# A change to a kernel

A Trainium2 kernel in raw Bass. Each change is traced through the code before it is run; then its result is given, and at the end why.

## The inputs

From the reference program:

~~~python
D_MODEL = 1024
BATCH = 1
SEQ = 256
DEPTH = 2
DEC_BATCH = 8
DEC_SEQ = 1
PAST_LEN = 1024
PAGE_SIZE = 128
N_A_LAYERS = DEPTH // 2
N_B_LAYERS = DEPTH - N_A_LAYERS
D_PLE = 256
D_FF = 2816
EPS = 1e-6
SSM_EXPAND = 2
D_INNER = SSM_EXPAND * D_MODEL
SSM_HEAD_DIM = 64
SSM_HEADS = D_INNER // SSM_HEAD_DIM
SSM_GROUPS = 8
HEADS_PER_GROUP = SSM_HEADS // SSM_GROUPS
D_STATE = 128
CONV_W = 4
CONV_DIM = D_INNER + 2 * SSM_GROUPS * D_STATE
SSD_CHUNK = 128
ATT_HEAD_DIM = 64
ATT_HEADS = D_MODEL // ATT_HEAD_DIM
ATT_KV_HEADS = 4
ATT_GROUP = ATT_HEADS // ATT_KV_HEADS
WINDOW = 128
Q_BLOCK = 128
ROPE_THETA = 10000.0
kernel_name = "yoco_mamba2_swa_sink_macaron_decoder_step"
F32 = jnp.float32
~~~

The reference program's inputs, by name, type and shape:

~~~text
x_prompt: float32 [1, 256, 1024]
x_sample: float32 [8, 1, 1024]
state_ssm: float32 [1, 8, 32, 64, 128]
state_conv: float32 [1, 8, 3, 4096]
cache_k: float32 [8, 128, 4, 64]
cache_v: float32 [8, 128, 4, 64]
p_prompt: float32 [2, 1, 256, 256]
p_sample: float32 [2, 8, 1, 256]
ffn1_norm: float32 [2, 1024]
ffn1_wi: float32 [2, 1024, 5632]
ffn1_wo: float32 [2, 2816, 1024]
mix_norm: float32 [2, 1024]
ffn2_norm: float32 [2, 1024]
ffn2_wi: float32 [2, 1024, 5632]
ffn2_wo: float32 [2, 2816, 1024]
ple_norm: float32 [2, 1024]
ple_gate: float32 [2, 1024, 1024]
ple_proj: float32 [2, 256, 1024]
ssm_in: float32 [1, 1024, 6176]
ssm_conv_w: float32 [1, 4, 4096]
ssm_conv_b: float32 [1, 4096]
ssm_dt_bias: float32 [1, 32]
ssm_a_log: float32 [1, 32]
ssm_d: float32 [1, 32]
ssm_norm: float32 [1, 2048]
ssm_out: float32 [1, 2048, 1024]
kv_norm: float32 [1024]
w_kv: float32 [1024, 512]
k_norm: float32 [64]
w_q: float32 [1, 1024, 1024]
q_norm: float32 [1, 64]
attn_sinks: float32 [1, 16]
w_o: float32 [1, 1024, 1024]
~~~

## The kernel

This version passes the check below. Parts that the changes do not touch are left out, as marked.

~~~python
from contextlib import ExitStack
import numpy as np
import concourse.bass as bass
from concourse import mybir
F32 = mybir.dt.float32
F32R = mybir.dt.float32r
ACT = mybir.ActivationFunctionType
ALU = mybir.AluOpType
AX = mybir.AxisListType
P = 128
D = 1024
KT = D // P
T = 256
SEQS = 8
N = T + SEQS
FT = 2816 // P
EPS = 1e-6
HEADS = 32
XT = 16
G = 8
CT = 32
WINDOW = 128
AH = 16
# ... lines 24 to 31 stand in the diff
    U0[_name] = sum(n for _, n in STAGES[:len(U0)])
A0, _a = {}, 0
for _name, _n in STAGES:
    A0[_name] = _a
    if not (_name[:3] in ("f1o", "f2o") or _name in ("sout", "o")):
# ... lines 37 to 43 stand in the diff
C_IND, C_SEL = C_MASK + 384, C_MASK + 388
NC_ = C_SEL + G
G_F1, G_MIX, G_F2, G_PLE, G_KV = 0, 16, 32, 48, 64
V_CW, V_CB, V_D, V_NG, V_ALOG, V_DTB, V_KN, V_QN, V_SINKD, V_SINK = 72, 200, 232, 248, 264, 265, 266, 267, 268, 269
NV = 269 + AH
# ... lines 49 to 55 left out
def trunk_kernel(nc, weights, xT, pT, cst, vec, convst, ssm0, kcT, vc_in, ck, cv,
                 y_out, ssm_p, conv_p, kv_p, ssm_s, conv_s, k_old, v_old, kv_new):
    dtx_rows = nc.dram_tensor("dtx_rows", (SEQS, XT * P), F32, kind="Internal").ap()
    with ExitStack() as ctx:
        def sb(name, shape, dt=F32):
            return ctx.enter_context(nc.sbuf_tensor(name, shape, dt))
        def sem(name):
            return ctx.enter_context(nc.semaphore(name))
        raw = sb("raw", [P, RING, UNIT])
# ... lines 65 to 67 left out
        xh = sb("xh", [P, KT, N], F32R)
        xl = sb("xl", [P, KT, N], F32R)
        sq = sb("sq", [P, KT * N])
        with nc.sbuf_tensor("h0", [P, 4, XT * P], F32) as h0buf_:
            h0buf = [h0buf_[:, b, :] for b in range(4)]
# ... lines 73 to 78 stand in the diff
        gu = sb("gu", [P, 4, N])
        rstd = sb("rstd", [P, N])
        cs = sb("cs", [P, NC_])
        vs = sb("vs", [P, NV])
# ... lines 83 to 85 left out
        bank = [ctx.enter_context(nc.psum_tensor(f"bank{b}", [P, 512], F32)) for b in range(8)]
        ident, tri, ones = cs[:, C_ID:C_ID + P], cs[:, C_TRI:C_TRI + P], cs[:, C_ONE:C_ONE + P]
        blk, rot = cs[:, C_BLK:C_BLK + P], cs[:, C_ROT:C_ROT + P]
        cosT, sinT, mask = cs[:, C_COS:C_COS + N], cs[:, C_SIN:C_SIN + N], cs[:, C_MASK:C_MASK + 384]
        sq3 = sq[:, :].rearrange("p (k n) -> p k n", k=KT)
        raw_landed = [sem(f"raw_landed{s}") for s in range(RING)]
        hi_ready = sem("hi_ready")
        lo_ready = sem("lo_ready")
        unit_used = sem("unit_used")
        a_free = sem("a_free")
        b_done = sem("b_done")
        b_free = sem("b_free")
        xh_ready = sem("xh_ready")
        xl_ready = sem("xl_ready")
        sq_ready = sem("sq_ready")
        sums_done = sem("sums_done")
        var_ready = sem("var_ready")
        std_ready = sem("std_ready")
        silu_done = sem("silu_done")
# ... lines 105 to 110 stand in the diff
        pl_ready = sem("pl_ready")
        pj_done = sem("pj_done")
        sig_done = sem("sig_done")
        dve_step = sem("dve_step")
# ... lines 115 to 117 left out
        x_final = sem("x_final")
# ... lines 119 to 158 left out
        kvh_ready = sem("kvh_ready")
        kvl_ready = sem("kvl_ready")
# ... lines 161 to 166 left out
        roped = sem("roped")
        v_tr = sem("v_tr")
        v_tok = sem("v_tok")
# ... lines 170 to 214 left out
        late = xact[:, 16:32, :].rearrange("p k n -> p (k n)")
        lateA, lateB = late[:, 0:2048], late[:, 2048:4096]
        Dm = [sq[:, 512 * b:512 * b + 512] for b in range(2)]
        xdt = [sq[:, 1024 + 256 * b:1280 + 256 * b] for b in range(2)]
        xte = [sq[:, 1536 + 256 * b:1792 + 256 * b] for b in range(2)]
        guf = gu[:, :, :].rearrange("p k n -> p (k n)")
# ... lines 221 to 227 stand in the diff
        kc = xf[:, 14 * N:14 * N + 2048].rearrange("p (k s w) -> p k s w", k=2, s=SEQS)
        vc = xf[:, 22 * N:22 * N + 2048].rearrange("p (s n) -> p s n", s=SEQS)
# ... lines 230 to 236 stand in the diff
        dm = small[:, 976:984]
        def link(eng, step, count, ins):
            count[0] += 1
            ins.then_inc(step, 1)
# ... lines 241 to 252 stand in the diff
                    sp.dma_start(raw[:, s, :], weights[bass.ds(i * RING + s, 1)].rearrange("u p n -> p (u n)")).then_inc(raw_landed[s], 16)
            for u in range(NU // RING * RING, NU):
                sp.wait_ge(lo_ready, u - RING + 1)
                sp.dma_start(raw[:, u % RING, :], weights[u]).then_inc(raw_landed[u % RING], 16)
            for m in range(KT):
                sp.wait_ge(x_final, KT + m + 1)
# ... lines 259 to 261 left out
        def _(pe):
            pe.sem_inc(unit_used, RING)
            def split_products(out, w, tile, rh, rl, start, stop):
                c = slice(tile * P, tile * P + P)
                pe.matmul(out, whi[:, w, c], rh, start=start, stop=False)
                pe.matmul(out, whi[:, w, c], rl, start=False, stop=False)
                return pe.matmul(out, wlo[:, w, c], rh, start=False, stop=stop)
            def unit_a(stage, i, j, b_wait=None, x_wait=False, rh=xh, rl=xl, kv_wait=False, banks=4):
                u, _, s = unit(U0[stage], i, j)
                out = bank[(A0[stage] + j) % banks]
                pe.wait_ge(lo_ready, u + 1)
                pe.wait_ge(a_free, A0[stage] + j + 4 * i + 5 - banks)
                if b_wait is not None:
                    pe.wait_ge(b_free, 8 * b_wait + (A0[stage] + j) % 4 + 1)
                for k in range(KT):
                    if x_wait:
                        pe.wait_ge(xl_ready, XREADY[stage] + k + 1)
                    if kv_wait:
                        pe.wait_ge(kvl_ready, k + 1)
# ... lines 281 to 296 stand in the diff
                    unit_a(stage, 0, j, x_wait=(j == 0))
                    if j == 1:
                        sums(stage, b_wait)
            def head_sum_(n_):
                pe.wait_ge(head_sq, n_ + 1)
                if n_ > 0:
                    pe.wait_ge(head_var, n_)
                pe.matmul(bank[5][:, 0:N], blk, aw[:, n_ % 2, :], start=True, stop=True).then_inc(head_sum, 1)
            def head_rot(n_, tile):
                pe.wait_ge(head_n, n_ + 1)
# ... lines 307 to 347 stand in the diff
                    pe.wait_ge(lo_ready, u + 1)
# ... lines 349 to 356 stand in the diff
            def chunk_in(k):
# ... lines 358 to 361 left out
                pe.matmul(bank[4][:, 0:128], xact[:, 16 + g, r], xact[:, 24 + g, r], start=True, stop=True)
# ... lines 363 to 370 left out
            def chunk_out(k):
# ... lines 372 to 385 left out
                if c == 1:
                    mm = pe.matmul(bank[3][:, 256:512], xact[:, 24 + g, 128:256], h1, start=True, stop=True)
                mm.then_inc(ssd_part, 1)
            def add_inter(g):
                pe.wait_ge(ssd_isc, g + 1)
                for n_ in range(2):
                    mm = pe.matmul(bank[6 + g % 2][:, 256 * n_ + 128:256 * n_ + 256], isc[:, 128 * n_:128 * n_ + 128], ident,
                                   start=False, stop=True, skip_group_check=True)
                mm.then_inc(ssd_tr, 1)
            def decode_state(q):
                pe.wait_ge(h0_landed[q % 4], 16 * (q // 4 + 1))
                for j in range(XT):
                    mm = pe.matmul(bank[2][:, 8 * j + q:8 * j + q + 1], h0buf[q % 4][:, 128 * j:128 * j + 128],
                                   c_d[:, j // 2, q:q + 1], start=True, stop=True)
                mm.then_inc(h0_used, 1)
            def norm_sums(g):
                pe.wait_ge(gated_sq, g + 1)
                if g > 0:
# ... lines 404 to 410 stand in the diff
            with pe.Fori(0, 7) as i:
                for j in range(5, 9):
                    unit_a("sin", i, j)
            def z_unit(s_):
                if s_ < XT:
# ... lines 416 to 420 left out
            for c in range(2):
# ... lines 422 to 424 left out
                mm = pe.matmul(bank[2][:, 128 * c:128 * c + 128], da4[c], tri, start=True, stop=True)
# ... lines 426 to 433 left out
            for s_ in range(2, SLOTS):
# ... lines 435 to 446 left out
                if s_ == SLOTS - 2:
                    pe.wait_ge(ssd_y, G)
                    for j in range(XT):
                        mm = pe.transpose(bank[3 + j // 4][0:SEQS, 128 * (j % 4):128 * (j % 4) + 128], dtx_d[:, j, :], ident)
                    mm.then_inc(dtx_tr, 1)
            pe.wait_ge(gated_var, G)
# ... lines 453 to 486 stand in the diff
                hs = slice(64 * b, 64 * b + 64)
                for q in range(SEQS):
                    for kp in range(2):
                        c_ = 8 * q + 4 * kp
                        mm = pe.matmul(bank[4 + b][:, c_:c_ + 4], kc[hs, kp, q, :], qf[hs, 4 * kp:4 * kp + 4, T + q],
# ... lines 492 to 521 left out
            for e in range(AH):
# ... lines 523 to 526 left out
                for n_ in range(3):
                    mm = pe.transpose(bank[6][:, 128 * n_:128 * n_ + 128], sm[:, b, 128 * n_:128 * n_ + 128], ident)
# ... lines 529 to 536 left out
                pe.matmul(ob[:, 0:128], vtok[:, 0, v_], pT_[:, b, 0:128], start=True, stop=True)
                pe.matmul(ob[:, 128:256], vtok[:, 0, v_], pT_[:, b, 128:256], start=True, stop=False)
# ... lines 539 to 546 stand in the diff
            steps = [0]
            def round_unit(u, q, s):
                act.wait_ge(raw_landed[s], q * 16 + 16)
                act.wait_ge(unit_used, u + 1)
                act.activation(whi[:, s, :], raw[:, s, :], ACT.Copy).then_inc(hi_ready, 1)
            def ahead(stage, i, j):
# ... lines 553 to 574 stand in the diff
                def round_h(i, p):
                    act.wait_ge(h_ready, FT * ffn + 2 * i + p + 1)
                    dst = hh[:, p, :] if isinstance(i, int) else hh[:, bass.ds(2 * i + p, 1), :].rearrange("p a n -> p (a n)")
                    act.activation(dst, gu[:, 2 * p + 1, :], ACT.Copy).then_inc(hh_ready, 1)
                ahead(stage, 0, 0)
                ahead(stage, 0, 1)
                if stage in NORM:
                    root(stage)
                act.preload_act_table(ACT.Silu)
                silu(0, 0)
                ahead(stage, 0, 2)
                round_h(0, 0)
# ... lines 587 to 592 stand in the diff
                    ahead(stage, i, 1)
                    round_h(i, 0)
                    ahead(stage, i, 2)
# ... lines 596 to 618 stand in the diff
                act.wait_ge(head_var, n_ + 1)
# ... lines 620 to 630 stand in the diff
            act.wait_ge(dt_d_step, 2)
            act.activation(zs[0:64, 1, :], zs[0:64, 1, :], ACT.Exp).then_inc(dt_a_step, 1)
# ... lines 633 to 642 left out
            def conv_silu(i, p, tile):
                t_ = xact[:, p, 0:T] if isinstance(i, int) else xact[:, bass.ds(tile, 1), 0:T].rearrange("p a n -> p (a n)")
# ... lines 645 to 680 left out
            for s_ in range(2, SLOTS):
# ... lines 682 to 695 left out
                if s_ in NORM_AT:
# ... lines 697 to 701 left out
                    if g % 4 == 3:
                        act.wait_ge(gated_var, g + 1)
                        v_ = xact[:, 2 * g - 6:2 * g + 1:2, :]
                        act.activation(v_, v_, ACT.Sqrt).then_inc(gated_std, 1)
                        for t in range(2 * g - 6, 2 * g + 2):
                            act.wait_ge(gn_ready, t + 1)
# ... lines 708 to 748 stand in the diff
            for e in range(AH):
# ... lines 750 to 753 left out
                act.activation(es[:, 2 * b:2 * b + 2], nmx[:, 2 * b:2 * b + 2], ACT.Exp, bias=vs[:, V_SINK + e:V_SINK + e + 1]).then_inc(s_exp, 1)
            for t in range(KT):
# ... lines 756 to 769 stand in the diff
            def low_unit(u, q, s):
                dve.wait_ge(hi_ready, u + 1)
                dve.tensor_tensor(wlo[:, s, :], raw[:, s, :], whi[:, s, :].bitcast(F32), ALU.subtract).then_inc(lo_ready, 1)
            def ahead(stage, i, j):
# ... lines 774 to 786 stand in the diff
            def add_b(stage, n, scale, gain, after):
                b = BSTAGE[stage]
                for m in range(KT):
                    if m < 7:
                        dve.wait_ge(b_done, 7 * b + m + 1)
                    else:
                        dve.wait_ge(unit_used, U0[stage] + n + RING)
                    dve.scalar_tensor_tensor(out=x[:, m, :], in0=bank[m][:, 0:N], scalar=scale, in1=x[:, m, :],
                                             op0=ALU.mult, op1=ALU.add).then_inc(b_free, 1)
# ... lines 796 to 801 stand in the diff
                dve.wait_ge(std_ready, NORM[stage] + 1)
                link(dve, dve_step, steps, dve.reciprocal(rstd[:, :], rstd[:, :]))
            def take(dst, stage, j, i=0, cols=slice(0, N), signal=True, banks=4):
# ... lines 805 to 811 stand in the diff
                    take(gu[:, 2 * p + 1, :], stage, 2 * p + 1, i)
                def hidden(i, p):
                    dve.wait_ge(silu_done, FT * ffn + 2 * i + p + 1)
                    dve.wait_ge(a_free, A0[stage] + 4 * i + 2 * p + 2 + 4)
                    dve.tensor_tensor(gu[:, 2 * p + 1, :], gu[:, 2 * p, :], gu[:, 2 * p + 1, :], ALU.mult).then_inc(h_ready, 1)
                def low_h(i, p):
                    dve.wait_ge(hh_ready, HREADY[out] + 2 * i + p + 1)
                    one = (lambda a: a[:, p, :]) if isinstance(i, int) else (lambda a: a[:, bass.ds(2 * i + p, 1), :].rearrange("p a n -> p (a n)"))
                    dve.tensor_tensor(one(hl), gu[:, 2 * p + 1, :], one(hh).bitcast(F32), ALU.subtract).then_inc(hl_ready, 1)
                ahead(stage, 0, 0)
                ahead(stage, 0, 1)
                if stage in NORM:
                    row_factor(stage)
                gate(0, 0)
                up(0, 0)
                hidden(0, 0)
                gate(0, 1)
                ahead(stage, 0, 2)
                low_h(0, 0)
                up(0, 1)
# ... lines 832 to 837 stand in the diff
                    up(i, 0)
                    ahead(stage, i, 1)
                    hidden(i, 0)
                    gate(i, 1)
                    ahead(stage, i, 2)
                    low_h(i, 0)
                    up(i, 1)
# ... lines 845 to 881 stand in the diff
            def head_norm(n_, tile, gain):
                w = aw[:, n_ % 2, :]
                dve.wait_ge(head_sum, n_ + 1)
                dve.tensor_scalar(w, bank[5][:, 0:N], 1.0 / 64, EPS, ALU.mult, ALU.add).then_inc(head_var, 1)
                dve.wait_ge(head_std, n_ + 1)
                link(dve, dve_step, steps, dve.reciprocal(w, w))
                dve.scalar_tensor_tensor(out=tile, in0=tile, scalar=vs[:, gain:gain + 1], in1=w, op0=ALU.mult, op1=ALU.mult).then_inc(head_n, 1)
            def rope(n_, tile):
                dve.wait_ge(rot_done, n_ + 1)
                dve.tensor_tensor(aw[:, 2, :], bank[6][:, 0:N], sinT, ALU.mult)
                link(dve, dve_step, steps, dve.tensor_tensor(tile, tile, cosT, ALU.mult))
                dve.tensor_tensor(tile, tile, aw[:, 2, :], ALU.add).then_inc(roped, 1)
# ... lines 894 to 900 stand in the diff
            ahead_all("f1o0", FT)
            add_b("f1o0", FT, 0.5, G_MIX, "sin")
            dve.memset(xraw[:, :, 0:3], 0.0)
            dve.memset(avec[32:64, :], 1.0)
            ahead("sin", 0, 0)
            row_factor("sin")
            t_, e_, m_, r_, s_, s2_, a_ = (zs[0:64, k, :] for k in range(7))
# ... lines 908 to 911 left out
            dve.tensor_tensor(t_, bank[A0["sin"] % 4][0:64, 0:N], rstd[0:64, :], ALU.mult).then_inc(a_free, 1)
# ... lines 913 to 967 left out
            for k in (0, 32):
                ins = dve.tensor_tensor(dgl[k:k + 32], ident[k:k + 32, k:k + 32].unsqueeze(1).to_broadcast([32, SEQS, HEADS]),
# ... lines 970 to 974 left out
            for k in range(3):
                link(dve, dve_step, steps, dve.tensor_tensor(cwork, convs[:, :, k, :], cw_(k), ALU.mult))
                ins = dve.tensor_tensor(csum, csum, cwork, ALU.add)
# ... lines 978 to 999 left out
            for k in (32, 96):
                ins = dve.tensor_tensor(cum4[k:k + 32], bank[2][k:k + 32, 0:256], cum4[k:k + 32].bitcast(F32), ALU.subtract)
# ... lines 1002 to 1065 left out
            def finish(g):
                dve.wait_ge(ssd_tr, g + 1)
                for n_ in range(2):
                    xt_ = xact[:, 2 * g + n_, 0:T]
                    ins = dve.scalar_tensor_tensor(out=xt_, in0=xt_, scalar=vs[:, V_D + 2 * g + n_:V_D + 2 * g + n_ + 1],
# ... lines 1071 to 1075 left out
            for s_ in range(2, SLOTS):
# ... lines 1077 to 1106 left out
                if s_ == SLOTS - 2:
                    dve.wait_ge(dtx_tr, 1)
                    for n_ in range(4):
                        ins = dve.tensor_copy(dtxt[:, 512 * n_:512 * n_ + 512], bank[3 + n_][0:SEQS, :])
# ... lines 1111 to 1152 stand in the diff
            dve.tensor_copy(sTd[:, 0:64], bank[4][:, 0:64])
            dve.tensor_copy(sTd[:, 64:128], bank[5][:, 0:64]).then_inc(dec_d, 1)
            dve.tensor_tensor(prod.rearrange("p (a b) -> p a b", a=2)[:, 0, :].rearrange("p (s k i) -> p s k i", s=SEQS, k=2),
                              qf[:, :, T:N].rearrange("p (k i) s -> p s k i", k=2),
                              kf[:, :, T:N].rearrange("p k s -> p s k").unsqueeze(3).to_broadcast([P, SEQS, 2, 4]), ALU.mult).then_inc(dec_d, 1)
# ... lines 1158 to 1172 left out
            for b in range(2):
# ... lines 1174 to 1177 left out
                ins = dve.tensor_tensor(o32[hs, :, T:N].rearrange("p (k i) s -> p s k i", k=2), od3,
# ... lines 1179 to 1203 left out
            for t in range(KT):
                dve.wait_ge(hh_ready, HREADY["o"] + t + 1)
# ... lines 1206 to 1216 stand in the diff
            pool.dma_start(k_old, ck).then_inc(old_out, 16)
# ... lines 1218 to 1265 left out
def in_a(w):
    m = w.shape[1] // P
    return w.reshape(KT, P, m, P).transpose(2, 1, 0, 3).reshape(m, P, UNIT)
def ffn_units(wi):
    return in_a(wi).reshape(2, FT, P, UNIT).transpose(1, 0, 2, 3).reshape(2 * FT, P, UNIT)
def in_b(w):
    return w.reshape(-1, P, UNIT)
def proj_units(w):
    return w.reshape(2, P, 2, 4, P).transpose(2, 1, 3, 0, 4).reshape(2, P, UNIT)
# ... lines 1275 to 1296 left out
def kernel(**inputs):
# ... lines 1298 to 1302 left out
    weights = np.concatenate([
# ... lines 1304 to 1314 stand in the diff
    fm = lambda r: r.T.reshape(-1, P, r.shape[0]).transpose(1, 0, 2)
    xT = fm(rows(a["x_prompt"][0], a["x_sample"][:, 0]))
# ... lines 1317 to 1325 left out
    vec = np.concatenate(v, axis=1)
# ... lines 1327 to 1337 left out
    ins = {k: nc.dram_tensor(k, v_.shape, mybir.dt.from_np(v_.dtype), kind="ExternalInput").ap() for k, v_ in arrays.items()}
# ... lines 1339 to 1356 left out
~~~

## The check

Each version is built for the chip and then run in the instruction-level simulator with its race detector on. The run must end, and the outputs must be finite and agree with the reference within bounds. A version can fail by a data race, a semaphore race, a deadlock, NaN or inf, wrong values, a read of memory that it has not written, or a refusal by the build. The simulator fills memory that was never written with NaN and refuses most reads of bytes that still belong to an earlier tile.

## Change 1, to the kernel above

~~~diff
--- before.py
+++ after.py
@@ -24,8 +24,8 @@
 RING = 4
 UNIT = KT * P
 SCALE = 64 ** -0.5
-STAGES = [("f1i0", 2 * FT), ("f1o0", FT), ("sin", 49), ("sout", XT), ("f2i0", 2 * FT), ("f2o0", FT), ("pp0", 2), ("pg0", 8),
-          ("kv", 4), ("f1i1", 2 * FT), ("f1o1", FT), ("q", 8), ("o", 8), ("f2i1", 2 * FT), ("f2o1", FT), ("pp1", 2), ("pg1", 8)]
+STAGES = [("f1i0", 2 * FT), ("f1o0", FT), ("sin", 49), ("sout", XT), ("f2i0", 2 * FT), ("pp0", 2), ("f2o0", FT), ("pg0", 8),
+          ("f1i1", 2 * FT), ("kv", 4), ("f1o1", FT), ("q", 8), ("o", 8), ("f2i1", 2 * FT), ("pp1", 2), ("f2o1", FT), ("pg1", 8)]
 NU = sum(n for _, n in STAGES)
 U0 = {}
 for _name, _n in STAGES:
@@ -37,7 +37,7 @@
         _a += 4 * _n if _name[:2] == "pp" else _n
 A0["end"] = _a
 BSTAGE = {"f1o0": 0, "sout": 1, "f2o0": 2, "f1o1": 3, "o": 4, "f2o1": 5}
-NORM = {"f1i0": 0, "sin": 1, "f2i0": 2, "pg0": 3, "kv": 4, "q": 5, "f2i1": 6, "pg1": 7}
+NORM = {"f1i0": 0, "sin": 1, "f2i0": 2, "pg0": 3, "f1i1": 4, "q": 5, "f2i1": 6, "pg1": 7}
 XREADY = {"f1i0": 0, "sin": 8, "f2i0": 16, "pg0": 24, "f1i1": 32, "q": 40, "f2i1": 48, "pg1": 56}
 HREADY = {"f1o0": 0, "sout": FT, "f2o0": FT + XT, "f1o1": 2 * FT + XT, "o": 3 * FT + XT, "f2o1": 3 * FT + XT + 8}
 C_ID, C_TRI, C_ONE, C_BLK, C_ROT, C_COS, C_SIN, C_MASK = 0, 128, 256, 384, 512, 640, 640 + N, 640 + 2 * N
@@ -73,6 +73,8 @@
         hh = sb("hh", [P, FT, N], F32R)
         hl = sb("hl", [P, FT, N], F32R)
         xact = sb("xact", [P, CT, N])
+        with nc.sbuf_tensor("xh2", [P, KT, N], F32R) as xh2, nc.sbuf_tensor("xl2", [P, KT, N], F32R) as xl2:
+            pass
         zs = sb("zs", [P, XT, N])
         ph = sb("ph", [P, 2, N], F32R)
         pl = sb("pl", [P, 2, N], F32R)
@@ -105,6 +107,7 @@
         h_ready = sem("h_ready")
         hh_ready = sem("hh_ready")
         hl_ready = sem("hl_ready")
+        w_init = sem("w_init")
         init = sem("init")
         p_landed = sem("p_landed")
         ph_ready = sem("ph_ready")
@@ -221,7 +224,7 @@
         cbb = [guf[:, 256 * b:256 * b + 256] for b in range(2)]
         isc, h1 = guf[:, 512:768], guf[:, 768:1024]
         xraw = guf[:, 0:4 * 260].rearrange("p (k n) -> p k n", k=4)
-        pj = zs[:, 0:8, :]
+        pj = xact[:, 0:8, :]
         qf, kf, vf = xact[:, 0:8, :], xact[:, 8:10, :], xact[:, 10:12, :]
         xf = xact[:, :, :].rearrange("p k n -> p (k n)")
         vtok = xf[:, 12 * N:12 * N + 512].rearrange("p (c n) -> p c n", c=2)
@@ -230,7 +233,7 @@
         o32 = zs[:, 0:8, :]
         sm = zs[:, 8:11, :].rearrange("p k n -> p (k n)")[:, 0:768].rearrange("p (b n) -> p b n", b=2)
         pT_ = zs[:, 11:14, :].rearrange("p k n -> p (k n)")[:, 0:768].rearrange("p (b n) -> p b n", b=2)
-        aw = sq[:, 0:4 * N].rearrange("p (k n) -> p k n", k=4)
+        aw = gu
         mx = small[:, 0:4]; nmx = small[:, 4:8]; rs = small[:, 8:12]; es = small[:, 12:16]; rr = small[:, 16:20]
         dS = small[:, 128:128 + 129]; dP = small[:, 260:260 + 129]; sTd = small[:, 400:528]
         prod = small[:, 528:656]; dgP = small[:, 656:784]; pTd = small[:, 784:912]; od = small[:, 912:976]
@@ -241,12 +244,13 @@
             eng.wait_ge(step, count[0])
         @block.sync
         def _(sp):
-            sp.dma_start(x[:, :, :], xT).then_inc(init, 16)
+            sp.dma_start(raw[:, 0, :], weights[0]).then_inc(raw_landed[0], 16)
+            sp.dma_start(x[:, :, :], xT).then_inc(w_init, 16)
+            sp.dma_start(vs[:, :], vec).then_inc(w_init, 16)
+            for s in range(1, RING):
+                sp.dma_start(raw[:, s, :], weights[s]).then_inc(raw_landed[s], 16)
             sp.dma_start(cs[:, :], cst).then_inc(init, 16)
-            sp.dma_start(vs[:, :], vec).then_inc(init, 16)
             sp.dma_start(convs, convst).then_inc(init, 16)
-            for s in range(RING):
-                sp.dma_start(raw[:, s, :], weights[s]).then_inc(raw_landed[s], 16)
             with sp.Fori(1, NU // RING) as i:
                 for s in range(RING):
                     sp.wait_ge(lo_ready, i * RING + (s - RING + 1))
@@ -281,16 +285,18 @@
                     mm = split_products(out[:, 0:N], s, k, rh[:, k, :], rl[:, k, :], k == 0, k == KT - 1)
                 mm.then_inc(unit_used, 1)
             def sums(stage, b_wait=None):
-                pe.wait_ge(sq_ready, NORM[stage] + 1)
+                if stage == "f1i0":
+                    pe.wait_ge(init, 32)
+                pe.wait_ge(sq_ready, 8 * NORM[stage] + 8)
                 if b_wait is not None:
                     pe.wait_ge(b_free, 8 * b_wait + 5)
                 for k in range(KT):
                     mm = pe.matmul(bank[4][:, 0:N], ones, sq3[:, k, :], start=k == 0, stop=k == KT - 1)
                 mm.then_inc(sums_done, 1)
-            def first_units(stage, n, b_wait, no_sums=False):
+            def first_units(stage, n, b_wait, **ops):
                 for j in range(n):
-                    unit_a(stage, 0, j, b_wait if j < 4 else None, x_wait=(j == 0))
-                    if j == 1 and not no_sums:
+                    unit_a(stage, 0, j, b_wait if j < 4 else None, x_wait=(j == 0), **ops)
+                    if j == 1:
                         sums(stage, b_wait)
             def first_units_p(stage, b_wait):
                 for j in range(KT):
@@ -307,41 +313,42 @@
                 if n_ > 0:
                     pe.wait_ge(roped, n_)
                 pe.matmul(bank[6][:, 0:N], rot, tile, start=True, stop=True).then_inc(rot_done, 1)
-            def head_norms(n0, n1):
-                for n_ in range(n0, n1):
-                    head_sum_(n_)
-                for n_ in range(n0, n1):
-                    head_rot(n_, kf[:, n_, :])
-            def ffn_in(stage, b_wait):
-                first_units(stage, 4, b_wait)
+            def ffn_in(stage, b_wait, **ops):
+                first_units(stage, 4, b_wait, **ops)
                 with pe.Fori(1, 2 * FT // RING) as i:
                     for j in range(RING):
-                        unit_a(stage, i, j)
-            def unit_b(stage, u, s, kt, where, order, first, last, hready):
+                        unit_a(stage, i, j, **ops)
+            def unit_b(stage, u, s, kt, where, order, first, hready):
                 pe.wait_ge(lo_ready, u + 1)
                 pe.wait_ge(hl_ready, hready)
                 rh, rl = (hh[:, kt, :], hl[:, kt, :]) if isinstance(kt, int) else (
                     hh[:, bass.ds(kt, 1), :].rearrange("p a n -> p (a n)"), hl[:, bass.ds(kt, 1), :].rearrange("p a n -> p (a n)"))
-                for n_, m in enumerate(order):
+                for m in order:
                     if first and m == 0:
                         pe.wait_ge(a_free, A0[where] + 4)
-                    mm = split_products(bank[m][:, 0:N], s, m, rh, rl, first, last)
-                    if last and n_ < 7:
-                        mm.then_inc(b_done, 1)
+                    mm = split_products(bank[m][:, 0:N], s, m, rh, rl, first, False)
                 mm.then_inc(unit_used, 1)
             def stage_b(stage, n, after):
                 h0_ = HREADY[stage]
                 u, _, s = unit(U0[stage], 0, 0)
-                unit_b(stage, u, s, 0, after, (4, 5, 6, 7, 0, 1, 2, 3), True, False, h0_ + 1)
-                loops = (n - 2) // RING
+                unit_b(stage, u, s, 0, after, (4, 5, 6, 7, 0, 1, 2, 3), True, h0_ + 1)
+                loops = (n - 3) // RING
                 with pe.Fori(0, loops) as i:
                     for j in range(1, RING + 1):
                         u, _, s = unit(U0[stage], i, j)
-                        unit_b(stage, u, s, i * RING + j, after, range(8), False, False, i * RING + (h0_ + j + 1))
-                for j in range(1 + loops * RING, n):
+                        unit_b(stage, u, s, i * RING + j, after, range(8), False, i * RING + (h0_ + j + 1))
+                for j in range(1 + loops * RING, n - 2):
                     u, _, s = unit(U0[stage], 0, j)
-                    unit_b(stage, u, s, j, after, range(8), False, j == n - 1, h0_ + j + 1)
-            def embed(stage, b_wait, layer):
+                    unit_b(stage, u, s, j, after, range(8), False, h0_ + j + 1)
+                pe.wait_ge(lo_ready, U0[stage] + n)
+                pe.wait_ge(hl_ready, h0_ + n)
+                for m in range(KT):
+                    for j in (n - 2, n - 1):
+                        mm = split_products(bank[m][:, 0:N], (U0[stage] + j) % RING, m, hh[:, j, :], hl[:, j, :], False, j == n - 1)
+                    if m < KT - 1:
+                        mm.then_inc(b_done, 1)
+                mm.then_inc(unit_used, 2)
+            def embed(stage, layer):
                 pe.wait_ge(pl_ready, layer + 1)
                 for j in range(2):
                     u, _, s = unit(U0[stage], 0, j)
@@ -349,8 +356,6 @@
                     for m in range(4):
                         a = A0[stage] + 4 * j + m
                         pe.wait_ge(a_free, a + 1)
-                        if j == 0:
-                            pe.wait_ge(b_free, 8 * b_wait + a % 4 + 1)
                         for k in range(2):
                             mm = split_products(bank[a % 4][:, 0:N], s, 2 * m + k, ph[:, k, :], pl[:, k, :], k == 0, k == 1)
                         mm.then_inc(unit_used if m == 3 else pj_done, 1)
@@ -404,7 +409,6 @@
                     pe.wait_ge(gated_var, g)
                 pe.matmul(bank[2][:, 0:N], ones, gsq[:, 0, :], start=True, stop=False)
                 pe.matmul(bank[2][:, 0:N], ones, gsq[:, 1, :], start=False, stop=True).then_inc(gated_sum, 1)
-            pe.wait_ge(init, 64)
             ffn_in("f1i0", None)
             stage_b("f1o0", FT, "sin")
             first_units("sin", 5, 0)
@@ -453,34 +457,28 @@
             pe.wait_ge(dtx_row, 1)
             stage_b("sout", XT, "f2i0")
             ffn_in("f2i0", 1)
-            stage_b("f2o0", FT, "pp0")
-            embed("pp0", 2, 0)
+            embed("pp0", 0)
+            stage_b("f2o0", FT, "pg0")
             first_units_p("pg0", 2)
+            ffn_in("f1i1", None, rh=xh2, rl=xl2)
             for j in range(4):
-                unit_a("kv", 0, j, rh=hh, rl=hl, kv_wait=(j == 0))
-                if j == 1:
-                    sums("kv", None)
-            head_norms(0, 2)
-            pe.wait_ge(a_free, A0["kv"] + 4 + 4)
-            pe.wait_ge(roped, 2)
-            for c in range(2):
-                for n_ in range(2):
-                    mm = pe.transpose(bank[7][:, 256 * c + 128 * n_:256 * c + 128 * n_ + 128], vf[:, n_, 128 * c:128 * c + 128], ident)
-            mm.then_inc(v_tr, 1)
-            first_units("f1i1", 4, None, no_sums=True)
-            with pe.Fori(1, 2 * FT // RING) as i:
-                for j in range(RING):
-                    unit_a("f1i1", i, j)
+                unit_a("kv", 0, j, kv_wait=(j == 0))
             stage_b("f1o1", FT, "q")
-            for t in range(KT + 2):
+            for t in range(KT + 3):
                 if t < KT:
                     unit_a("q", 0, t, 3 if t < 4 else None, x_wait=(t == 0))
+                if t == 0:
+                    pe.wait_ge(b_free, 8 * 4)
+                    for c in range(2):
+                        for n_ in range(2):
+                            mm = pe.transpose(bank[7][:, 256 * c + 128 * n_:256 * c + 128 * n_ + 128], vf[:, n_, 128 * c:128 * c + 128], ident)
+                    mm.then_inc(v_tr, 1)
                 if t == 1:
                     sums("q", 3)
-                if 1 <= t <= KT:
-                    head_sum_(2 + t - 1)
-                if t >= 2:
-                    head_rot(2 + t - 2, qf[:, t - 2, :])
+                if t < KT + 2:
+                    head_sum_(t)
+                if t > 0:
+                    head_rot(t - 1, kf[:, t - 1, :] if t < 3 else qf[:, t - 3, :])
             pe.wait_ge(roped, 10)
             pe.wait_ge(cache_in, 32)
             for b in range(2):
@@ -539,8 +537,8 @@
                 pe.matmul(ob[:, 128:256], vtok[:, 1, v_], pT_[:, b, 256:384], start=False, stop=True).then_inc(pv_done, 1)
             stage_b("o", 8, "f2i1")
             ffn_in("f2i1", 4)
-            stage_b("f2o1", FT, "pp1")
-            embed("pp1", 5, 1)
+            embed("pp1", 1)
+            stage_b("f2o1", FT, "pg1")
             first_units_p("pg1", 5)
         @block.scalar
         def _(act):
@@ -553,22 +551,27 @@
                 if U0[stage] + RING + j < NU:
                     round_unit(*unit(U0[stage] + RING, i, j))
             def ahead_all(stage, n):
+                n -= 2
                 if n >= 8:
                     with act.Fori(0, n // RING) as i:
                         for j in range(RING):
                             ahead(stage, i, j)
                 for j in range(n // RING * RING if n >= 8 else 0, n):
                     ahead(stage, 0, j)
-            def split_x(gain, b_stage):
+            def split_tile(m, gain, xh=xh):
+                act.activation(xh[:, m, :], x[:, m, :], ACT.Copy, scale=vs[:, gain + m:gain + m + 1]).then_inc(xh_ready, 1)
+                act.activation(sq3[:, m, :], x[:, m, :], ACT.Square).then_inc(sq_ready, 1)
+            def split_x(gain, b_stage, stage=None, n=0):
                 for m in range(KT):
                     if b_stage is not None:
                         act.wait_ge(b_free, 8 * b_stage + m + 1)
-                    act.activation(xh[:, m, :], x[:, m, :], ACT.Copy, scale=vs[:, gain + m:gain + m + 1]).then_inc(xh_ready, 1)
-                act.activation(sq[:, :], x[:, :, :].rearrange("p k n -> p (k n)"), ACT.Square).then_inc(sq_ready, 1)
+                    split_tile(m, gain)
+                for j in range(max(n - 2, 0), n):
+                    ahead(stage, 0, j)
             def root(stage):
                 act.wait_ge(var_ready, NORM[stage] + 1)
                 act.activation(rstd[:, :], rstd[:, :], ACT.Sqrt).then_inc(std_ready, 1)
-            def ffn_in(stage, out, ffn):
+            def ffn_in(stage, out, ffn, aside=None):
                 def silu(i, p):
                     act.wait_ge(a_free, A0[stage] + 4 * i + 2 * p + 1 + 4)
                     act.activation(gu[:, 2 * p, :], gu[:, 2 * p, :], ACT.Silu).then_inc(silu_done, 1)
@@ -587,6 +590,8 @@
                 silu(0, 1)
                 ahead(stage, 0, 3)
                 round_h(0, 1)
+                if aside:
+                    aside()
                 with act.Fori(1, 2 * FT // RING) as i:
                     ahead(stage, i, 0)
                     silu(i, 0)
@@ -596,23 +601,24 @@
                     silu(i, 1)
                     ahead(stage, i, 3)
                     round_h(i, 1)
-            def embed(stage, gate, layer):
-                ahead(stage, 0, 0)
-                ahead(stage, 0, 1)
-                ahead(gate, 0, 0)
-                ahead(gate, 0, 1)
+            def gates(gate, layer, gain):
                 root(gate)
-                for j in range(KT):
-                    act.wait_ge(a_free, A0[gate] + j + 1 + 4)
-                    act.activation(gu[:, j % 4, :], gu[:, j % 4, :], ACT.Sigmoid).then_inc(sig_done, 1)
-                    if j >= 2:
+                for j in range(KT + 2):
+                    if j < KT:
+                        act.wait_ge(a_free, A0[gate] + j + 1 + 4)
+                        act.activation(gu[:, j % 4, :], gu[:, j % 4, :], ACT.Sigmoid).then_inc(sig_done, 1)
                         ahead(gate, 0, j)
+                    if gain is not None and j >= 2:
+                        act.wait_ge(x_final, j - 1)
+                        split_tile(j - 2, gain, xh2)
             def split_p(layer):
                 act.wait_ge(p_landed, 16 * (layer + 1))
                 act.activation(ph[:, :, :], gsq[:, :, :], ACT.Copy).then_inc(ph_ready, 1)
             def head_square(n_, tile, a):
                 act.wait_ge(a_free, a + 1 + 4)
-                if n_ > 1:
+                if n_ < 2:
+                    act.wait_ge(hl_ready, HREADY["o"])
+                else:
                     act.wait_ge(head_n, n_ - 1)
                 act.activation(aw[:, n_ % 2, :], tile, ACT.Square).then_inc(head_sq, 1)
             def head_root(n_):
@@ -620,11 +626,11 @@
                 act.activation(aw[:, n_ % 2, :], aw[:, n_ % 2, :], ACT.Sqrt).then_inc(head_std, 1)
             for u in range(RING):
                 round_unit(*unit(0, 0, u))
-            act.wait_ge(init, 64)
+            act.wait_ge(w_init, 32)
             split_x(G_F1, None)
             ffn_in("f1i0", "f1o0", 0)
             ahead_all("f1o0", FT)
-            split_x(G_MIX, 0)
+            split_x(G_MIX, 0, "f1o0", FT)
             ahead("sin", 0, 0)
             root("sin")
             act.activation(avec[0:32, :], vs[0:32, V_ALOG:V_ALOG + 1], ACT.Exp).then_inc(dt_a_step, 1)
@@ -708,41 +714,30 @@
                             act.activation(hh[:, t, :], zs[:, t, :], ACT.Copy).then_inc(hh_ready, 1)
             ahead_all("sout", XT)
             act.wait_ge(dtx_out, 16)
-            split_x(G_F2, 1)
+            split_x(G_F2, 1, "sout", XT)
             act.wait_ge(gated_sum, 8)
             act.dma_start(gsq[:, :, :], pT[0]).then_inc(p_landed, 16)
-            ffn_in("f2i0", "f2o0", 1)
-            split_p(0)
+            ffn_in("f2i0", "f2o0", 1, lambda: split_p(0))
+            ahead("pp0", 0, 0)
+            ahead("pp0", 0, 1)
             ahead_all("f2o0", FT)
-            split_x(G_PLE, 2)
-            embed("pp0", "pg0", 0)
-            for m in range(KT):
-                act.wait_ge(x_final, m + 1)
-                act.activation(hh[:, m, :], x[:, m, :], ACT.Copy, scale=vs[:, G_KV + m:G_KV + m + 1]).then_inc(kvh_ready, 1)
-            act.activation(sq[:, :], x[:, :, :].rearrange("p k n -> p (k n)"), ACT.Square).then_inc(sq_ready, 1)
-            for m in range(KT):
-                act.activation(xh[:, m, :], x[:, m, :], ACT.Copy, scale=vs[:, G_F1 + 8 + m:G_F1 + 8 + m + 1]).then_inc(xh_ready, 1)
+            split_x(G_PLE, 2, "f2o0", FT)
+            gates("pg0", 0, G_F1 + 8)
+            def kv_high():
+                for m in range(KT):
+                    act.activation(xh[:, m, :], x[:, m, :], ACT.Copy, scale=vs[:, G_KV + m:G_KV + m + 1]).then_inc(kvh_ready, 1)
+            ffn_in("f1i1", "f1o1", 2, kv_high)
             for j in range(4):
                 ahead("kv", 0, j)
-                if j == 1:
-                    root("kv")
-                    head_square(0, kf[:, 0, :], A0["kv"])
-                    head_square(1, kf[:, 1, :], A0["kv"] + 1)
-            head_root(0)
-            head_root(1)
-            ffn_in("f1i1", "f1o1", 2)
             ahead_all("f1o1", FT)
-            split_x(G_MIX + 8, 3)
-            ahead("q", 0, 0)
-            ahead("q", 0, 1)
-            root("q")
-            for t in range(KT + 1):
+            split_x(G_MIX + 8, 3, "f1o1", FT)
+            for t in range(KT + 2):
+                head_square(t, kf[:, t, :] if t < 2 else qf[:, t - 2, :], A0["kv"] + t if t < 2 else A0["q"] + t - 2)
                 if t < KT:
-                    head_square(2 + t, qf[:, t, :], A0["q"] + t)
-                if t >= 1:
-                    head_root(2 + t - 1)
-                if 2 <= t < KT:
                     ahead("q", 0, t)
+                head_root(t)
+                if t == 1:
+                    root("q")
             act.wait_ge(dec_a_go, 1)
             act.activation(dP, dS, ACT.Exp, bias=dm[:, 1:2], accum_out=dm[:, 2:3])
             act.activation(dm[:, 3:4], dm[:, 1:2], ACT.Exp, bias=vs[:, V_SINKD:V_SINKD + 1]).then_inc(dec_a, 1)
@@ -756,14 +751,14 @@
                 act.wait_ge(o_read, 2 * t + 2)
                 act.activation(hh[:, t, :], o32[:, t, :], ACT.Copy).then_inc(hh_ready, 1)
             ahead_all("o", 8)
-            split_x(G_F2 + 8, 4)
-            act.wait_ge(pl_ready, 1)
+            split_x(G_F2 + 8, 4, "o", 8)
             act.dma_start(gsq[:, :, :], pT[1]).then_inc(p_landed, 16)
-            ffn_in("f2i1", "f2o1", 3)
-            split_p(1)
+            ffn_in("f2i1", "f2o1", 3, lambda: split_p(1))
+            ahead("pp1", 0, 0)
+            ahead("pp1", 0, 1)
             ahead_all("f2o1", FT)
-            split_x(G_PLE + 8, 5)
-            embed("pp1", "pg1", 1)
+            split_x(G_PLE + 8, 5, "f2o1", FT)
+            gates("pg1", 1, None)
         @block.vector
         def _(dve):
             steps = [0]
@@ -774,13 +769,14 @@
                 if U0[stage] + RING + j < NU:
                     low_unit(*unit(U0[stage] + RING, i, j))
             def ahead_all(stage, n):
+                n -= 2
                 if n >= 8:
                     with dve.Fori(0, n // RING) as i:
                         for j in range(RING):
                             ahead(stage, i, j)
                 for j in range(n // RING * RING if n >= 8 else 0, n):
                     ahead(stage, 0, j)
-            def low_x(m, gain, n_):
+            def low_x(m, gain, n_, xh=xh, xl=xl):
                 dve.wait_ge(xh_ready, n_ + m + 1)
                 dve.scalar_tensor_tensor(out=xl[:, m, :], in0=x[:, m, :], scalar=vs[:, gain + m:gain + m + 1],
                                          in1=xh[:, m, :].bitcast(F32), op0=ALU.mult, op1=ALU.subtract).then_inc(xl_ready, 1)
@@ -796,6 +792,8 @@
                     if m > 0:
                         low_x(m - 1, gain, XREADY[after])
                 low_x(7, gain, XREADY[after])
+                for j in range(n - 2, n):
+                    ahead(stage, 0, j)
             def row_factor(stage):
                 dve.wait_ge(sums_done, NORM[stage] + 1)
                 dve.tensor_scalar(rstd[:, :], bank[4][:, 0:N], 1.0 / D, EPS, ALU.mult, ALU.add).then_inc(var_ready, 1)
@@ -805,7 +803,7 @@
                 dve.wait_ge(unit_used, U0[stage] + j + 4 * i + 1 + RING)
                 ins = dve.tensor_tensor(dst, bank[(A0[stage] + j) % banks][:, cols], rstd[:, cols], ALU.mult)
                 return ins.then_inc(a_free, 1) if signal else ins
-            def ffn_in(stage, out, ffn):
+            def ffn_in(stage, out, ffn, aside=None):
                 def gate(i, p):
                     take(gu[:, 2 * p, :], stage, 2 * p, i)
                 def up(i, p):
@@ -832,6 +830,8 @@
                 ahead(stage, 0, 3)
                 hidden(0, 1)
                 low_h(0, 1)
+                if aside:
+                    aside()
                 with dve.Fori(1, 2 * FT // RING) as i:
                     gate(i, 0)
                     ahead(stage, i, 0)
@@ -845,37 +845,35 @@
                     ahead(stage, i, 3)
                     hidden(i, 1)
                     low_h(i, 1)
-            def embed(stage, gate, layer, kv):
-                def gated_add(j):
-                    t_ = gu[:, j % 4, :]
-                    dve.wait_ge(sig_done, KT * layer + j + 1)
-                    link(dve, dve_step, steps, dve.tensor_tensor(t_, t_, pj[:, j, :], ALU.mult))
-                    dve.tensor_tensor(x[:, j, :], x[:, j, :], t_, ALU.add).then_inc(x_final, 1)
+            def embed(stage, layer):
                 for j in range(2):
-                    ahead(stage, 0, j)
                     for m in range(4):
                         if m < 3:
                             dve.wait_ge(pj_done, 3 * (2 * layer + j) + m + 1)
                         else:
                             dve.wait_ge(unit_used, U0[stage] + j + 1 + RING)
                         dve.tensor_copy(pj[:, 4 * j + m, :], bank[(A0[stage] + 4 * j + m) % 4][:, 0:N]).then_inc(a_free, 1)
-                ahead(gate, 0, 0)
-                ahead(gate, 0, 1)
+                    ahead(stage, 0, j)
+            def gates(gate, layer, gain):
+                def gated_add(j):
+                    t_ = gu[:, j % 4, :]
+                    dve.wait_ge(sig_done, KT * layer + j + 1)
+                    link(dve, dve_step, steps, dve.tensor_tensor(t_, t_, pj[:, j, :], ALU.mult))
+                    dve.tensor_tensor(x[:, j, :], x[:, j, :], t_, ALU.add).then_inc(x_final, 1)
                 row_factor(gate)
-                for j in range(KT):
-                    take(gu[:, j % 4, :], gate, j)
-                    if j >= 2:
+                for j in range(KT + 3):
+                    if j < KT:
+                        take(gu[:, j % 4, :], gate, j)
+                    if 1 <= j <= KT:
+                        gated_add(j - 1)
+                    if j < KT:
                         ahead(gate, 0, j)
-                    if j > 0:
-                        gated_add(j - 1)
-                gated_add(KT - 1)
-                if kv:
-                    for m in range(KT):
-                        low_kv(m)
+                    if gain is not None and j >= 3:
+                        low_x(j - 3, gain, XREADY["f1i1"], xh2, xl2)
             def low_kv(m):
                 dve.wait_ge(kvh_ready, m + 1)
-                dve.scalar_tensor_tensor(out=hl[:, m, :], in0=x[:, m, :], scalar=vs[:, G_KV + m:G_KV + m + 1],
-                                         in1=hh[:, m, :].bitcast(F32), op0=ALU.mult, op1=ALU.subtract).then_inc(kvl_ready, 1)
+                dve.scalar_tensor_tensor(out=xl[:, m, :], in0=x[:, m, :], scalar=vs[:, G_KV + m:G_KV + m + 1],
+                                         in1=xh[:, m, :].bitcast(F32), op0=ALU.mult, op1=ALU.subtract).then_inc(kvl_ready, 1)
             def low_p(layer):
                 dve.wait_ge(ph_ready, layer + 1)
                 dve.tensor_tensor(pl[:, :, :], gsq[:, :, :], ph[:, :, :].bitcast(F32), ALU.subtract).then_inc(pl_ready, 1)
@@ -894,7 +892,7 @@
             dve.sem_inc(a_free, 4)
             for u in range(RING):
                 low_unit(*unit(0, 0, u))
-            dve.wait_ge(init, 64)
+            dve.wait_ge(w_init, 32)
             for m in range(KT):
                 low_x(m, G_F1, 0)
             ffn_in("f1i0", "f1o0", 0)
@@ -1111,42 +1109,35 @@
                     ins.then_inc(dtx_row, 1)
             ahead_all("sout", XT)
             add_b("sout", XT, 1.0, G_F2, "f2i0")
-            ffn_in("f2i0", "f2o0", 1)
-            low_p(0)
+            ffn_in("f2i0", "f2o0", 1, lambda: low_p(0))
+            embed("pp0", 0)
             ahead_all("f2o0", FT)
             add_b("f2o0", FT, 0.5, G_PLE, "pg0")
-            embed("pp0", "pg0", 0, True)
-            for m in range(KT):
-                low_x(m, G_F1 + 8, XREADY["f1i1"])
-            ahead("kv", 0, 0)
-            ahead("kv", 0, 1)
-            row_factor("kv")
-            take(kf[:, 0, :], "kv", 0)
-            take(kf[:, 1, :], "kv", 1)
-            ahead("kv", 0, 2)
-            ahead("kv", 0, 3)
-            take(vf[:, 0, :], "kv", 2)
-            take(vf[:, 1, :], "kv", 3)
-            for n_ in range(2):
-                head_norm(n_, kf[:, n_, :], V_KN)
-            for n_ in range(2):
-                rope(n_, kf[:, n_, :])
-            dve.wait_ge(v_tr, 1)
-            dve.tensor_copy(vtok, bank[7][:, :].rearrange("p (c n) -> p c n", c=2)).then_inc(v_tok, 1)
-            ffn_in("f1i1", "f1o1", 2)
+            gates("pg0", 0, G_F1 + 8)
+            ffn_in("f1i1", "f1o1", 2, lambda: [low_kv(m) for m in range(KT)])
+            for j in range(4):
+                take((kf if j < 2 else vf)[:, j % 2, :], "kv", j)
+                ahead("kv", 0, j)
             ahead_all("f1o1", FT)
             add_b("f1o1", FT, 0.5, G_MIX + 8, "q")
-            ahead("q", 0, 0)
-            ahead("q", 0, 1)
-            row_factor("q")
-            for t in range(KT + 2):
+            for t in range(KT + 3):
+                if t == 1:
+                    head_norm(1, kf[:, 1, :], V_KN)
+                    rope(0, kf[:, 0, :])
+                    ahead("q", 0, 1)
+                    row_factor("q")
+                    take(qf[:, 0, :], "q", 0)
+                    take(qf[:, 1, :], "q", 1)
+                    dve.wait_ge(v_tr, 1)
+                    dve.tensor_copy(vtok, bank[7][:, :].rearrange("p (c n) -> p c n", c=2)).then_inc(v_tok, 1)
+                    continue
+                if 2 <= t < KT:
+                    take(qf[:, t, :], "q", t)
+                if t < KT + 2:
+                    head_norm(t, kf[:, 0, :] if t == 0 else qf[:, t - 2, :], V_KN if t == 0 else V_QN)
+                if t > 1:
+                    rope(t - 1, kf[:, 1, :] if t == 2 else qf[:, t - 3, :])
                 if t < KT:
-                    take(qf[:, t, :], "q", t)
-                if 1 <= t <= KT:
-                    head_norm(2 + t - 1, qf[:, t - 1, :], V_QN)
-                if t >= 2:
-                    rope(2 + t - 2, qf[:, t - 2, :])
-                if 2 <= t < KT:
                     ahead("q", 0, t)
             dve.wait_ge(dec_p, 1)
             dve.wait_ge(roped, 10)
@@ -1206,11 +1197,11 @@
                 dve.tensor_tensor(hl[:, t, :], o32[:, t, :], hh[:, t, :].bitcast(F32), ALU.subtract).then_inc(hl_ready, 1)
             ahead_all("o", 8)
             add_b("o", 8, 1.0, G_F2 + 8, "f2i1")
-            ffn_in("f2i1", "f2o1", 3)
-            low_p(1)
+            ffn_in("f2i1", "f2o1", 3, lambda: low_p(1))
+            embed("pp1", 1)
             ahead_all("f2o1", FT)
             add_b("f2o1", FT, 0.5, G_PLE + 8, "pg1")
-            embed("pp1", "pg1", 1, False)
+            gates("pg1", 1, None)
         @block.gpsimd
         def _(pool):
             steps = [0]
@@ -1304,11 +1295,10 @@
         ffn_units(a["ffn1_wi"][0]), in_b(a["ffn1_wo"][0]),
         in_a(np.tile(ssm_in[:, 6144:6176], (1, 4))), in_a(ssm_in[:, 2048:6144]), in_a(ssm_in[:, 0:2048]),
         in_b(a["ssm_out"][0]),
-        ffn_units(a["ffn2_wi"][0]), in_b(a["ffn2_wo"][0]), proj_units(a["ple_proj"][0]), in_a(a["ple_gate"][0]),
-        in_a(a["w_kv"]),
-        ffn_units(a["ffn1_wi"][1]), in_b(a["ffn1_wo"][1]),
+        ffn_units(a["ffn2_wi"][0]), proj_units(a["ple_proj"][0]), in_b(a["ffn2_wo"][0]), in_a(a["ple_gate"][0]),
+        ffn_units(a["ffn1_wi"][1]), in_a(a["w_kv"]), in_b(a["ffn1_wo"][1]),
         in_a(a["w_q"][0].reshape(D, AH, 64)[:, perm].reshape(D, D)), in_b(a["w_o"][0].reshape(AH, 64, D)[perm].reshape(D, D)),
-        ffn_units(a["ffn2_wi"][1]), in_b(a["ffn2_wo"][1]), proj_units(a["ple_proj"][1]), in_a(a["ple_gate"][1]),
+        ffn_units(a["ffn2_wi"][1]), proj_units(a["ple_proj"][1]), in_b(a["ffn2_wo"][1]), in_a(a["ple_gate"][1]),
     ])
     assert weights.shape == (NU, P, UNIT)
     rows = lambda p, s: np.concatenate([p, s])
~~~

### Trace

1. Hunks in order.
- STAGES puts pp0/pp1 before f2o0/f2o1 and kv after f1i1. NORM gives slot 4 to f1i1.
- xh2/xl2 are allocated in a closed `with`, just ahead of zs.
- w_init is a new semaphore. pj moves from zs to xact[0:8], and aw from sq to gu.
- SP start order changes: w_init counts x and vs, init counts cs and convs.
- PE: `sums` waits on 8 counts per norm, stage_b merges its last two units, embed drops b_free, kv runs after f1i1, and the q loop carries the K heads.
- ACT: split_tile, gates, kv_high, asides, deferred aheads. DVE: the mirror of these, with embed and gates split. Host: weights reordered.

2. Tables. U0: f1i0 0, f1o0 44, sin 66, sout 115, f2i0 131, pp0 175, f2o0 177, pg0 199, f1i1 207, kv 251, f1o1 255, q 277, o 285, f2i1 293, pp1 337, f2o1 339, pg1 361, NU 369. The host concatenation has the same order. A0: f2i0 93, pp0 137, f2o0 145, pg0 145, f1i1 153, kv 197, q 201, f2i1 209, pp1 253, pg1 261. The numbering is consecutive, so `a_free >= a+1` (base 4) still means that take a-4, the previous user of bank a%4, is done.

3. Space. xh2 and xl2 are 8·264·4 = 8448 bytes each, 16896 together; zs is 16·264·4 = 16896. They alias zs[0:8] and zs[8:16], as h0 is freed ahead of later buffers, so the peak does not grow. Does live zs data get destroyed? ACT and DVE finish reading zs for sout before gates("pg0") writes. o32, sm and pT_ are written in attention, after PE's f1i1 reads. Unprinted gpsimd lines could touch zs, but nothing printed does.

4. Start. SP sends x and vs to w_init (32); ACT and DVE wait for 32. cs and convs reach init 32, and PE waits for that before `ones` in the first sums. DVE meets cs and convs only after sums_done, so it is ordered behind them. Whether an omitted line still waits for init 64 cannot be seen.

5. stage_b. For n=22: unit 0, four loops give 1..16, then 17..19, then 20 and 21 merged. For n=16: 1..12, 13, then 14 and 15. For n=8: 1..4, 5, then 6 and 7. Every kt appears once, `stop` falls on n-1, and b_done rises for m 0..6, 7 per stage. `mm.then_inc(unit_used, 2)` comes after both units, so add_b's m=7 wait of U0+n+RING is met exactly. The skill overview says that compute semaphores increment by 1; whether the builder objects to 2 on a matmul is not shown, and it remains a risk.

6. Deferred aheads: can PE starve? The tail needs lo_ready U0+n, and unit n-1 is filled by ahead n-5, inside ahead_all(n-2). Aheads n-2 and n-1 wait for the merged increment and are issued after split_x and add_b, which need only b_done, b_free and unit_used. The next stage's first two units come from aheads n-4 and n-3 (sin 66 and 67 from 18 and 19), enough for sums after j=1. Order on ACT and DVE matches: tail, then the next stage. No cycle.

7. sq. split_tile adds 8 per norm, in the order f1i0, sin, f2i0, pg0, f1i1, q, f2i1, pg1; `8 * NORM[stage] + 8` fits. An overwrite follows root of the previous norm, hence sums_done. DVE's gated_add rewrites x after row_factor, which waited for sums and so for the Square reads.

8. pp0. Its banks are 137%4=1 onward, guarded by a_free. Units 175 and 176 come from f2i0 aheads 40 and 41. low_p in the aside supplies pl. stage_b("f2o0") waits a_free 149 before bank 0, which covers all 8 copies. pj in xact[0:8] is read by gates before q writes qf there; in layer 1 the attention reads precede pp1. kc and vc start at 14N, clear of it.

9. pg0 now directly follows f2o0, and first_units_p passes no b_wait. Does unit 0 overwrite a bank that add_b still reads? A0 145 gives bank 1. Its first matmul waits xl_ready 25 from low_x(0), which DVE issues after add m=1. The VectorE queue is strict FIFO and the next op starts after the pipe empties by the PSUM and VectorE pages (one that is not held may start earlier). low_x(0) also reads vs and xh across the same partitions, so it starts in the same quadrant and may not be held, but its increment comes at its own completion behind the earlier op on the same pipe. The existing code rests on the same kind of completion: rope's bank 6 read carries no increment and PE reuses the bank after `roped`. Unit 1 (bank 2) follows all eight xl waits, hence low_x(7) after add 7. pg1 has 261%4=1 too. This closes, more thinly than an explicit b_free.

10. gates, layer 0. ACT j=0: a_free 150, sigmoid, ahead. j=2: x_final 1, split tile 0 into xh2. j=9: x_final 8, tile 7. DVE j=1: gated_add(0); j=3: low_x(0) needs xh_ready 33, given at ACT j=2; j=10: low_x(7) needs 40, given at j=9 after gated_add(7) at DVE j=8. Each wait points to an earlier step. gu slot j%4 is reused after gated_add(j-4).

11. f1i1 and kv. f1i1 reads xh2/xl2 behind xl_ready 33..40, through **ops. kv_high overwrites xh after round_h(0,1), so PE is past pg0; low_kv likewise for xl. kv waits kvl_ready and takes with f1i1's rstd; x is unchanged until add_b f1o1, so the factor is the same. f1o1 waits a_free 205, which covers kv's takes.

12. q loop. PE t=0: q0, b_free 32 (f1o1 all added), transposes of vf into bank 7, head_sum 0 on bank 5. ACT t=0: hl_ready HREADY["o"] = 3·22+16, the total through f1i1, so gu is free for aw; square, ahead q0, root 0. DVE t=0: head_norm 0, ahead q0.
 t=1: PE q1, sums, head_sum 1, rot 0. DVE norm 1, rope 0, ahead, row_factor, takes 0 and 1, vtok. ACT square 1, ahead, head_root 1, root("q"). The order agrees on each engine.
 t=4: PE needs unit 281, filled by ahead q0, and a_free 206, met by take 0. t=10: rot 9, rope 9 on qf[7]. aw slot n%2 waits head_n n-1, meaning norm n-2 is over. `roped` reaches 10 and also covers the bank 7 copy.

13. The removed `act.wait_ge(pl_ready, 1)`: the pT[1] load into gsq follows split_x on b_stage 4, whose b_free comes from DVE long after low_p(0). Ordered.

14. Weighing. No count, bank or buffer in the printed lines fails. The riskiest access is pg0's first write to bank 1 without b_free, closed by `pe.wait_ge(xl_ready, XREADY[stage] + k + 1)` behind add m=1. What remains is the increment of 2, and unseen gpsimd lines on init, zs or xact. The forecast is a pass.

Verdict before the run: it passes the check (chance of passing: 80 in 100).

### Result

The version passed the check.

## Why change 1 passed

A near version failed with a data race:

~~~text
RaceCondition: Single-core race (core 0)
WRITE(xh) without proper synchronization with prior op READ(xh) which is PE instruction #5302, but this WRITE is only synchronized with PE instructions through #5251.
Prior Instruction I-2940 :  PE Matmult out=[dt.float32@bank2_set:[[512, 128], [1, 264]]] in=[dt.float32r@xh_set:[[2112, 128], [1, 264]], dt.float32r@wlo_set:[[4096, 128], [1, 128]]] start_tensor_calc=False stop_tensor_calc=False tile_size=(128, 128) tile_position=(0, 0) 
[cut]
~~~

From that version to this one (the hunks that bear on the fault; 2 others are left out):

~~~diff
--- before.py
+++ after.py
@@ -74,5 +74,5 @@
         hl = sb("hl", [P, FT, N], F32R)
         xact = sb("xact", [P, CT, N])
-        with nc.sbuf_tensor("kvh", [P, KT, N], F32R) as kvh, nc.sbuf_tensor("kvl", [P, KT, N], F32R) as kvl:
+        with nc.sbuf_tensor("xh2", [P, KT, N], F32R) as xh2, nc.sbuf_tensor("xl2", [P, KT, N], F32R) as xl2:
             pass
         zs = sb("zs", [P, XT, N])
@@ -461,7 +461,7 @@
             stage_b("f2o0", FT, "pg0")
             first_units_p("pg0", 2)
-            ffn_in("f1i1", None)
+            ffn_in("f1i1", None, rh=xh2, rl=xl2)
             for j in range(4):
-                unit_a("kv", 0, j, rh=kvh, rl=kvl, kv_wait=(j == 0))
+                unit_a("kv", 0, j, kv_wait=(j == 0))
             stage_b("f1o1", FT, "q")
             for t in range(KT + 3):
@@ -559,5 +559,5 @@
                 for j in range(n // RING * RING if n >= 8 else 0, n):
                     ahead(stage, 0, j)
-            def split_tile(m, gain):
+            def split_tile(m, gain, xh=xh):
                 act.activation(xh[:, m, :], x[:, m, :], ACT.Copy, scale=vs[:, gain + m:gain + m + 1]).then_inc(xh_ready, 1)
                 act.activation(sq3[:, m, :], x[:, m, :], ACT.Square).then_inc(sq_ready, 1)
@@ -611,5 +611,5 @@
                     if gain is not None and j >= 2:
                         act.wait_ge(x_final, j - 1)
-                        split_tile(j - 2, gain)
+                        split_tile(j - 2, gain, xh2)
             def split_p(layer):
                 act.wait_ge(p_landed, 16 * (layer + 1))
@@ -726,5 +726,5 @@
             def kv_high():
                 for m in range(KT):
-                    act.activation(kvh[:, m, :], x[:, m, :], ACT.Copy, scale=vs[:, G_KV + m:G_KV + m + 1]).then_inc(kvh_ready, 1)
+                    act.activation(xh[:, m, :], x[:, m, :], ACT.Copy, scale=vs[:, G_KV + m:G_KV + m + 1]).then_inc(kvh_ready, 1)
             ffn_in("f1i1", "f1o1", 2, kv_high)
             for j in range(4):
@@ -777,5 +777,5 @@
                 for j in range(n // RING * RING if n >= 8 else 0, n):
                     ahead(stage, 0, j)
-            def low_x(m, gain, n_):
+            def low_x(m, gain, n_, xh=xh, xl=xl):
                 dve.wait_ge(xh_ready, n_ + m + 1)
                 dve.scalar_tensor_tensor(out=xl[:, m, :], in0=x[:, m, :], scalar=vs[:, gain + m:gain + m + 1],
@@ -870,9 +870,9 @@
                         ahead(gate, 0, j)
                     if gain is not None and j >= 3:
-                        low_x(j - 3, gain, XREADY["f1i1"])
+                        low_x(j - 3, gain, XREADY["f1i1"], xh2, xl2)
             def low_kv(m):
                 dve.wait_ge(kvh_ready, m + 1)
-                dve.scalar_tensor_tensor(out=kvl[:, m, :], in0=x[:, m, :], scalar=vs[:, G_KV + m:G_KV + m + 1],
-                                         in1=kvh[:, m, :].bitcast(F32), op0=ALU.mult, op1=ALU.subtract).then_inc(kvl_ready, 1)
+                dve.scalar_tensor_tensor(out=xl[:, m, :], in0=x[:, m, :], scalar=vs[:, G_KV + m:G_KV + m + 1],
+                                         in1=xh[:, m, :].bitcast(F32), op0=ALU.mult, op1=ALU.subtract).then_inc(kvl_ready, 1)
             def low_p(layer):
                 dve.wait_ge(ph_ready, layer + 1)
~~~

In the passing version `split_tile(j - 2, gain, xh2)` writes the next stage's high part while PE may still be in pg0, which reads xh. That is where the near version broke.

In the near version the same call wrote xh. At ACT step j=2 the waits cover pg0 unit 2 (`a_free` 152) and `x_final` 1, while `a_free` lets units 3 to 6 run on, and each unit reads all eight tiles of xh. The message says the write was synchronized through PE #5251 and names a read at #5302 on bank2 with wlo. The gap of 51 is likely units 3 and 4 (24 products each) plus the third product of unit 5: bank (145+5)%4 = 2, tile 0, `wlo` times `rh`. That assumes the ids count matmuls alone.

Now f1i1 reads xh2 by `ffn_in("f1i1", None, rh=xh2, rl=xl2)`, and low_x takes xl2, so neither gates write touches pg0's operands. xh is next rewritten in kv_high, after round_h(0,1). That waits `h_ready` 46, which follows the take of f1i1 unit 3, so pg0 is finished. The rule, from the message, is that a write must be ordered after every prior read of the same bytes of a buffer.

The trace in hindsight. The forecast was right. Step 11 decided most of it: `kv_high` comes after round_h(0,1), so PE has left pg0. Step 10 traced the counts into xh2 but never said that writing xh there would race with pg0, and step 14 ranked pg0's bank 1 as riskiest instead.

Step 6, "need only b_done, b_free and unit_used", is false: add_b's low_x also waits `dve.wait_ge(xh_ready, n_ + m + 1)`; still no cycle. Step 9, "first_units_p passes no b_wait", is false as worded: unit_a gets none, but `sums(stage, b_wait)` does.

The pass settles for the simulator that `mm.then_inc(unit_used, 2)` is accepted and that no left-out line (steps 3, 4) breaks the run. On a chip: not run.

To carry over. When a split of the next stage's operand is moved forward into a stage that still reads the old one, check whether its per-tile wait covers the reader's last unit; if not, as here, the new data needs its own buffer, or the split has to wait until the reader's last unit is done.
